# A change to a kernel

A Trainium2 kernel in raw Bass. Each change is traced through the code before it is run; then its result is given, and at the end why.

## The inputs

From the reference program:

~~~python
D_MODEL = 1024
BATCH = 1
SEQ = 512
DEPTH = 1
GRID_W = 64
CTX_LEN = 256
N_Q_HEADS = 8
N_KV_HEADS = 2
HEAD_DIM = 64
GROUP = N_Q_HEADS // N_KV_HEADS
ATTN_DIM = N_Q_HEADS * HEAD_DIM
KV_DIM = N_KV_HEADS * HEAD_DIM
CONV_DIM = D_MODEL - ATTN_DIM
MIX_DIM = ATTN_DIM + CONV_DIM
CONV_K = 3
OFF_K = ATTN_DIM
OFF_V = OFF_K + KV_DIM
OFF_B = OFF_V + KV_DIM
OFF_C = OFF_B + CONV_DIM
OFF_U = OFF_C + CONV_DIM
MIX_IN_DIM = OFF_U + CONV_DIM
D_FF = 2816
N_MOD = 9
ROPE_THETA = 10000.0
Q_BLOCK = 128
ATTN_SCALE = HEAD_DIM ** -0.5
EPS = 1e-6
D_MIX = D_MODEL
RET_HEADS = 4
RET_WIDTH = D_MIX // 2
RET_DK = RET_WIDTH // RET_HEADS
RET_DV = RET_WIDTH // RET_HEADS
GLA_HEADS = 4
GLA_WIDTH = D_MIX - RET_WIDTH
GLA_DV = GLA_WIDTH // GLA_HEADS
GLA_DK = GLA_DV // 2
GLA_RANK = 16
GLA_GATE_NORM = 16.0
CHUNK = 64
ROPE_BASE = 10000.0
N_KEYS = 128
N_EXPERTS = N_KEYS * N_KEYS
PEER_HEADS = 8
PEER_TOPK = 16
PEER_DQ = 256
PEER_BLOCK = 128
N_MOD_2 = 6
IN_COLS = sum(IN_SIZES)
def setup_inputs(seed=0):
    out = dict(first_inputs(seed))
    for name, value in second_inputs(seed + 1).items():
        if name != "x":
            out[name + "_2"] = value
    return out
def setup_inputs(seed=0):
    import zlib
    import numpy as np
    out = dict(_drawn_inputs(seed))
    spreads = {}
    factors = {'norm_ffn1': 4.836,
     'q_norm': 8.0,
     'k_norm': 8.0,
     'attn_out_norm': 3.888,
     'conv_out_norm': 3.896,
     'norm_ffn2': 5.283,
     'norm1_w_2': 5.11,
     'norm2_w_2': 4.561,
     'gla_gk_bias_f_2': 7.121,
     'gla_gk_bias_b_2': 7.716,
     'norm_f_w_2': 2.837}
    for name, (base, spread) in spreads.items():
        noise = np.random.default_rng([zlib.crc32(name.encode()), seed]).standard_normal(out[name].shape)
        drawn = base * np.exp(spread * noise) if base else spread * noise
        out[name] = __import__('jax').numpy.asarray(drawn.astype(out[name].dtype))
    for name, factor in factors.items():
        out[name] = (out[name] * factor).astype(out[name].dtype)
    return out
~~~

## The kernel

This version passes the check below. Parts that the changes do not touch are left out, as marked.

~~~python
from contextlib import ExitStack
import concourse.bass as bass
import numpy as np
from concourse import mybir
F32 = mybir.dt.float32
F32R = mybir.dt.float32r
U32 = mybir.dt.uint32
I32 = mybir.dt.int32
ALU = mybir.AluOpType
ACT = mybir.ActivationFunctionType
AX_X = mybir.AxisListType.X
ds = bass.ds
P = 128
D = 1024
# ... lines 15 to 17 left out
TC = T + C
# ... lines 19 to 23 left out
TILE = KD * P
SLOT = 4096
# ... lines 26 to 28 left out
MOD_COLS = 4 * P
# ... lines 30 to 36 left out
RET_SCALE = 128 ** -0.5
GLA_SCALE = 64 ** -0.5
CHUNK = 64
NCH = T // CHUNK
# ... lines 41 to 47 stand in the diff
for _name, _n in (("tokens", 6), ("ffn1_in", 44), ("ffn1_out", 16), ("q", 4), ("k", 1), ("v", 1), ("gb", 4), ("vT", 1),
                  ("gc", 4), ("u", 4), ("rope_q", 4), ("rope_k", 1), ("kdup", 2), ("scores", 32),
                  ("mix_out", 8), ("ffn2_in", 22), ("ffn2_out", 8), ("tokens2", 2), ("rq", 4), ("rk", 4),
                  ("rv", 8), ("rg", 4), ("gq", 2), ("gk", 2), ("gv", 8), ("gg", 4), ("lr", 1),
                  ("rope_r", 8), ("decay", 4), ("ret", 24), ("gla0", 9), ("gla1", 9), ("w_out", 8),
                  ("peer_q", 16), ("keys", 2), ("peer_s", 8), ("xb", 4), ("xtok", 4), ("rows", 2)):
    UNIT[_name] = _at
# ... lines 55 to 72 left out
ROWS = {}
# ... lines 74 to 82 left out
CONST = {}
# ... lines 84 to 89 left out
N_CONST = _at
# ... lines 91 to 97 left out
def constants():
    t = np.zeros((P, N_CONST), np.float32)
    def put(name, value):
        at, n = CONST[name]
# ... lines 102 to 126 left out
    for name, dim, place in (("pairs", HD, (p % 64) // 2), ("halves", 128, p % 64)):
        n = dim // 4
        inv = (np.float32(10000.0) ** (-np.arange(n, dtype=np.float32) / n)).astype(np.float32)
        ang = np.concatenate([(tok // 64).astype(np.float32)[:, None] * inv,
                              (tok % 64).astype(np.float32)[:, None] * inv], 1).T
        rope += [np.cos(ang)[place], np.sin(ang)[place]]
    dist = np.arange(N_DIST)[None, :] - 384 - p[:, None]
    return {"const": t, "dist": dist.astype(np.float32), "rope": np.concatenate(rope, 1).astype(np.float32)}
def grouped(inputs):
    out = {}
    for name in ("w_ada", "w_mod_2"):
# ... lines 138 to 143 stand in the diff
            return ctx.enter_context(nc.sbuf_tensor(name, [parts, cols], dt))
        def sb_split(name, cols):
            at = -(-nc.sbuf_base // 32) * 32
            return sb(name, cols), nc.alloc_sbuf_tensor_at(name + "_parts", [P, cols], F32R, offset=at)
        def pb(name, shape):
            return ctx.enter_context(nc.psum_tensor(name, shape, F32))
        def sem(name):
            return ctx.enter_context(nc.semaphore(name))
        acc = pb("acc", [P, 4, 512])
# ... lines 153 to 155 left out
        cst = sb("cst", N_CONST)
        resid = sb("resid", KD * TC)
        hid, hid_parts = sb_split("hid", 2 * KD * TC)
        wring, wring_parts = sb_split("wring", 2 * SLOT)
        modw = sb("modw", 2 * TILE)
        arena, arena_parts = sb_split("arena", 17148)
# ... lines 162 to 166 left out
        squares = sb("squares", 2 * TC)
        rstd = sb("rstd", TC)
        tmp = sb("tmp", TC)
# ... lines 170 to 174 left out
        modrows = sb("modrows", MOD_COLS)
        def c_(name, parts=P):
            at, n = CONST[name]
            return cst[0:parts, at:at + n]
        def v_(name, j=0, n=1):
            at = ROWS[name][0] + j
            return vec[:, at:at + n]
        ident, ones = c_("ident"), c_("ones")
# ... lines 183 to 205 left out
        def hi(at, *shape):
            n = int(np.prod(shape))
            v = hid[:, at:at + n]
            if len(shape) == 2:
                return v.rearrange("p (a b) -> p a b", a=shape[0])
            if len(shape) == 3:
                return v.rearrange("p (a b c) -> p a b c", a=shape[0], b=shape[1])
            return v
# ... lines 214 to 228 left out
        gq = modw[:, 0:2 * T].rearrange("p (a t) -> p a t", a=2)
        lr = modw[0:32, 2 * T:2 * T + TC]
        dist, cos_halves, sin_halves = hi(0, N_DIST), hi(1152, T), hi(1664, T)
        DX, DC = hi(3072, 2, N_DX), hi(4864, 2, N_DC)
        la = hi(6144, 2 * 2, TC).rearrange("p (d a) t -> p d a t", d=2)
        retP = hi(9216, 2, T)
        gG, gE, gkt, gS = ar(6144, 2, TC), ar(7680, 2, TC), ar(9216, 2, T), ar(10240, 2, NCH, P)
        gla_decay = dec[:, 48:64].rearrange("p (a c) -> p a c", a=2)
# ... lines 237 to 260 stand in the diff
        tok_loaded, tok2_loaded = sem("tok_loaded"), sem("tok2_loaded")
        const_loaded, vec_loaded = sem("const_loaded"), sem("vec_loaded")
        dist_loaded, keys_loaded = sem("dist_loaded"), sem("keys_loaded")
        w_loaded = [sem(f"w_loaded{i}") for i in range(W_RING)]
        w_high, w_ready = sem("w_high"), sem("w_ready")
        f_loaded = [sem(f"f_loaded{i}") for i in range(2)]
# ... lines 267 to 273 stand in the diff
        rows_zeroed, vec_turned, vec_ready, cond_ready = sem("rows_zeroed"), sem("vec_turned"), sem("vec_ready"), sem("cond_ready")
        sq_ready, sq_used, rstd_ready = sem("sq_ready"), sem("sq_used"), sem("rstd_ready")
        h_scaled, h_ready, x1_ready = sem("h_scaled"), sem("h_ready"), sem("x1_ready")
        silu_ready = sem("silu_ready")
        dve_step, act_step = sem("dve_step"), sem("act_step")
        normed = sem("normed")
        copied = sem("copied")
        negmax_ready, exp_ready, prob_ready = sem("negmax_ready"), sem("exp_ready"), sem("prob_ready")
        probT_ready, probT_act, probT_dve = sem("probT_ready"), sem("probT_act"), sem("probT_dve")
        o_ready, o_copied = sem("o_ready"), sem("o_copied")
        mods_ready, conv_ready = sem("mods_ready"), sem("conv_ready")
        pairs_loaded, halves_loaded = sem("pairs_loaded"), sem("halves_loaded")
        decay_abs, decay_exp, la_ready, ln_ready = sem("decay_abs"), sem("decay_exp"), sem("la_ready"), sem("ln_ready")
        dist_arg, dist_exp, dist_done = sem("dist_arg"), sem("dist_exp"), sem("dist_done")
# ... lines 288 to 297 stand in the diff
        out_stored, inv_ready = sem("out_stored"), sem("inv_ready")
        block = ctx.enter_context(nc.Block())
        class Tally:
            def __init__(self):
                self.sq = self.job = self.step = 0
        def pairs(eng, steps, body, first=0):
            for s in range(first):
                body(s // 2, s % 2)
            if steps // 2 > first // 2:
# ... lines 307 to 311 left out
        def emptied(eng, u):
            eng.wait_ge(acc_free[u % 2], u // 2 + CREDIT)
        @block.tensor
        def _(pe):
# ... lines 316 to 381 left out
                nc.tensor.matmul(bank, c_("zero"), cst[:, 0:512], start=True, stop=True)
# ... lines 383 to 389 left out
            def ffn_in(name, width, halves, h_before, mods=False):
# ... lines 391 to 393 left out
                def step(i, blk):
                    for q in range(units):
                        sub, hf = q // halves, q % halves
                        u0 = base + q
                        b = 2 * (u0 % 2)
                        pe.wait_ge(acc_free[u0 % 2], i * halves + (u0 // 2 + 1))
                        for m in range(2):
# ... lines 401 to 403 left out
                            for k in range(KD):
                                if isinstance(i, int) and q == 0 and m == 0:
                                    pe.wait_ge(h_ready, h_before + k + 1)
                                at = slice(hf * width, (hf + 1) * width)
# ... lines 408 to 419 left out
            def ffn_out(name, width, halves, ff, uses, mods=False):
                base = UNIT[name]
                def step(i, p):
                    pe.wait_ge(f_loaded[p], i * 32 + (uses * 128 + 32))
                    for hf in range(halves):
                        u0 = base + p * halves + hf
                        b = 2 * (u0 % 2)
                        pe.wait_ge(acc_free[u0 % 2], i * halves + (u0 // 2 + 1))
                        for f in range(FT):
                            mm = product(acc[:, b, 0:width], Wf[:, p, f, :],
                                         ff[:, f, hf * width:(hf + 1) * width], f, FT - 1)
                        mm.then_inc(acc_ready, 1)
                    if mods:
                        mod_later(p, i + OUT_HALVES // 2, 1, i * 32 + 16 * (2 * FT + p + 1), stage=2 if isinstance(i, int) else 0)
# ... lines 434 to 565 left out
            for u in range(4):
                b = begin(UNIT["decay"] + u)
                at = (u // 2) * 256 + (u % 2) * P
# ... lines 569 to 596 left out
            for d in range(2):
# ... lines 598 to 608 left out
                for pr in range(2):
                    for hh in range(2):
                        h, at = 2 * pr + hh, pr * P + hh * 64
# ... lines 612 to 615 left out
                for pr in range(2):
                    b = begin(base + 3 + pr)
                    for c in range(NCH):
                        rows = slice(64 * (c % 2), 64 * (c % 2) + 64)
                        for hh in range(2):
                            h, at = 2 * pr + hh, pr * P + hh * 64
# ... lines 622 to 625 left out
                def gla_out(h):
                    emptied(pe, base + 5 + h)
                    for r in range(4):
                        nc.tensor.matmul(banks[h][:, r * P:(r + 1) * P], gv[:, r, h * P:(h + 1) * P],
                                         gP[:, h % 2, r * P:(r + 1) * P], start=(d == 0 and r == 0), stop=False,
                                         skip_group_check=True)
# ... lines 632 to 673 left out
            for t in range(4):
# ... lines 675 to 679 left out
                mm.then_inc(acc_ready, 1)
            for t in range(4):
                b = begin(UNIT["xtok"] + t)
                for j in range(KD):
                    mm = nc.tensor.transpose(acc[:, b + j // 4, (j % 4) * P:(j % 4 + 1) * P], x_[:, j, t * P:(t + 1) * P], ident)
                mm.then_inc(acc_ready, 1)
            pe.wait_ge(rowsrc_ready, 16)
            for w in range(2):
                b = begin(UNIT["rows"] + w)
                for j in range(KD):
                    mm = nc.tensor.matmul(acc[:, b + j // 4, (j % 4) * P:(j % 4 + 1) * P], rowsrc[:, (w * KD + j), :],
                                          ident, start=True, stop=True)
# ... lines 692 to 714 stand in the diff
            def link(ins):
                n.step += 1
                ins.then_inc(act_step, 1)
                act.wait_ge(act_step, n.step)
            def run(o, i, func, **kw):
                return nc.scalar.activation(o, i, func, **kw)
            def unit(u):
                act.wait_ge(acc_ready, u + 1)
                return 2 * (u % 2)
            def wide(b, cols=1024):
                return acc[:, b:b + 2, :].rearrange("p a n -> p (a n)")[:, 0:cols]
            def halves(o):
                return o.rearrange("p (a t) -> p a t", a=2)
            def stat(tiles, t, source, used=0, meanwhile=()):
                for j in range(tiles):
                    if n.sq >= 2:
                        act.wait_ge(sq_used, n.sq - 1)
                    run(sq[:, n.sq % 2, 0:t], source(j), ACT.Square).then_inc(sq_ready, 1)
# ... lines 733 to 764 left out
            def silus(name, width, halves, mods=False):
                base, s0, units = UNIT[name], TILE_OF[name], 2 * halves
                def step(i, w=None):
                    for q in range(units):
                        u0 = base + q
                        act.wait_ge(acc_ready, i * units + (u0 + 1))
                        run(sg[:, u0 % 2, 0:width], acc[:, 2 * (u0 % 2), 0:width], ACT.Silu).then_inc(silu_ready, 1)
                        if q % halves == halves - 1 and not (isinstance(i, int) and i == FT // 2 - 1):
                            for m in range(2):
                                high_part(s0 + W_RING + 2 * (q // halves) + m, i)
                        if mods:
                            group, source = i * 2 + (FIRST_GROUPS + (q + 1) // 2), w
                            if isinstance(i, int):
                                source = a["w_ada"] if group < ADA_GROUPS else a["w_mod_2"]
                            if source is a["w_mod_2"]:
                                group = group - ADA_GROUPS
                            mod_load(source, group, (q + 1) % 2, i * units + (FIRST_HALVES + q + 1))
# ... lines 782 to 795 left out
            at, rows = ROWS["conv_w"]
            act.dma_start(rows1[at:at + rows, :], a["conv_w"].rearrange("l k (j q) -> (l k j) q", q=P)).then_inc(vec_loaded, 16)
            for name in ("q_norm", "k_norm"):
                for hf in range(2):
                    at = ROWS[name][0]
# ... lines 801 to 835 left out
            def take(name, t, o, func=ACT.Copy, cols=T):
                u = UNIT[name] + t
                b = unit(u)
                src = acc[:, b, 0:T] if cols == T else acc[:, b:b + 2, 0:HALF]
                run(o, src, func).then_inc(acc_free[u % 2], 1)
# ... lines 841 to 869 left out
            for step in range(32 + 4):
# ... lines 871 to 885 left out
                if step >= 7 and (step - 7) % 4 == 0 or step == 35:
                    h = (step - 7) // 4
                    act.wait_ge(o_ready, h + 1)
                    rows = slice(64 * (h % 2), 64 * (h % 2) + 64)
                    run(mixT[rows, h // 2, :], misc[rows, :], ACT.Copy).then_inc(o_copied, 1)
            def heads(j):
                act.wait_ge(o_copied, 8)
                return mixT[:, j, :]
# ... lines 894 to 972 left out
            for h in range(4):
                def head(j, h=h):
                    act.wait_ge(o_copied, 9 + h)
                    return rq[:, h, :]
# ... lines 977 to 998 left out
            for h in range(4):
                act.wait_ge(gla_o, 4 + h + 1)
                run(og[:, h, :], banks[h], ACT.Copy).then_inc(o_copied, 1)
# ... lines 1002 to 1004 left out
            for h in range(4):
                def head(j, h=h):
                    act.wait_ge(o_copied, 13 + h)
                    return og[:, h, :]
                stat(1, T, head, 17 + h)
# ... lines 1010 to 1013 left out
            behind("w_out")
            shift(4, hi512r, lo512, ADA_TILES + 3 * KD, T, 3)
            for t in range(16):
# ... lines 1017 to 1028 stand in the diff
            for w, dst in enumerate((g2row, nfrow)):
# ... lines 1030 to 1060 stand in the diff
            n = Tally()
            V = nc.vector
            def link(ins):
                n.step += 1
                ins.then_inc(dve_step, 1)
                dve.wait_ge(dve_step, n.step)
            def unit(u):
                dve.wait_ge(acc_ready, u + 1)
                return 2 * (u % 2)
            def free(ins, u):
                ins.then_inc(acc_free[u % 2], 1)
            def wide(b, cols=1024):
                return acc[:, b:b + 2, :].rearrange("p a n -> p (a n)")[:, 0:cols]
# ... lines 1074 to 1078 left out
            def scale(norm, high, low, part, t, tile):
                kinds = ((0, 0, T), (1, T, TC))[:1 if t == T else 2]
                for j in range(KD + 1):
                    if j < KD:
                        for c, lo, up_to in kinds:
                            ins = V.scalar_tensor_tensor(low[:, j, lo:up_to], x_[:, j, lo:up_to], gain[:, norm, j, c:c + 1], rstd[:, lo:up_to],
                                                         ALU.mult, ALU.mult)
                        ins.then_inc(h_scaled, 1)
                    if j >= 1:
                        dve.wait_ge(h_high, 8 * norm + j)
                        for c, lo, up_to in kinds:
                            ins = V.scalar_tensor_tensor(part[:, j - 1, lo:up_to], low[:, j - 1, lo:up_to],
# ... lines 1091 to 1095 left out
            def modulation(stage, first, last, gain_of, half_of):
# ... lines 1097 to 1100 left out
                for norm, name, tile in gain_of:
                    ins = V.scalar_tensor_tensor(gain[:, norm], mod[:, tile:tile + KD, :], 1.0,
# ... lines 1103 to 1110 left out
            def swiglu(name, width, sides, done, mods=False):
                units, base = 2 * sides, UNIT[name]
                def step(i):
                    for q in range(units):
                        u0 = base + q
                        sub, hf = q // sides, q % sides
                        dve.wait_ge(silu_ready, i * units + (done + q + 1))
                        free(V.tensor_tensor(arena[:, ds(i * 2 * width * sides + (sub * sides + hf) * width, width)],
                                             sg[:, u0 % 2, 0:width], acc[:, 2 * (u0 % 2) + 1, 0:width], ALU.mult), u0)
                        if mods and q % 2 == 1:
                            mod_rows(misc[:, :], i * 2 + (FIRST_GROUPS + q // 2))
# ... lines 1122 to 1124 left out
            def residual(name, sides, ffn, mods=False):
                base = UNIT[name]
                def step(i, p):
                    for hf in range(sides):
                        u0 = base + p * sides + hf
                        dve.wait_ge(acc_ready, i * 2 * sides + (u0 + 1))
                        at, b = 0, 2 * (u0 % 2)
                        parts = [(0, 0, T)] if sides == 1 else [(0, 0, HALF)] if hf == 0 else [(0, HALF, T), (1, T, TC)]
                        for kind, lo, hi_ in parts:
                            x1 = resid[:, ds(i * 2 * TC + (p * TC + lo), hi_ - lo)]
                            ins = V.scalar_tensor_tensor(x1, acc[:, b, at:at + hi_ - lo],
                                                         halfg[:, ds(i * 4 + (16 * ffn + 2 * p + kind), 1)], x1,
                                                         ALU.mult, ALU.add)
                            at += hi_ - lo
                        free(ins, u0)
                    if mods and p == 1:
                        mod_rows(misc[:, :], i + OUT_HALVES // 2)
# ... lines 1142 to 1190 left out
            for t in range(5):
                width, dst = (T, qT[:, t, :]) if t < 4 else (TC, kT)
# ... lines 1193 to 1266 left out
            def take(name, t, o, src):
                u = UNIT[name] + t
                b = unit(u)
                free(V.tensor_copy(o, src(b)), u)
# ... lines 1271 to 1318 left out
            for d in range(2):
# ... lines 1320 to 1344 left out
                for pr in range(2):
                    if d == 0:
                        G4 = chunks(gG[:, pr, 0:T])
                        V.tensor_tensor(chunks(gE[:, pr, 0:T]), G4[:, :, CHUNK - 1:CHUNK].to_broadcast([P, NCH, CHUNK]), G4, ALU.subtract)
                        ins = V.tensor_tensor(gE[:, pr, T:TC], gG[:, pr, TC - 1:TC].to_broadcast([P, C]), gG[:, pr, T:TC], ALU.subtract)
                    else:
                        ins = V.tensor_tensor(gE[:, pr, :], gG[:, pr, :], la[:, d, pr, :], ALU.subtract)
# ... lines 1352 to 1361 left out
                for pr in range(2):
                    u = base + 3 + pr
                    b = unit(u)
                    for i in range(NCH - 1):
                        c = order[i]
                        ins = V.scalar_tensor_tensor(gS[:, pr, order[i + 1], :], gS[:, pr, c, :], gla_decay[:, pr, c:c + 1],
# ... lines 1368 to 1390 left out
            scale(4, hi512r, lo512, lo512r, T, ADA_TILES + 3 * KD)
            for t in range(1, 16, 2):
                take("peer_q", t, pq[:, t, :], lambda b: acc[:, b, :])
            for g in range(2):
                take("keys", g, kTr[:, 8 * g:8 * g + 8, :], lambda b: wide(b).rearrange("p (j n) -> p j n", j=8))
            for g in range(2):
                emptied(dve, UNIT["keys"] + g)
            for w in range(2):
# ... lines 1399 to 1498 stand in the diff
            def low_part(s, turn=0):
                pool.wait_ge(w_high, turn * W_RING + (s + 1))
                p, cols = s % W_RING, 32 if s == TILE_OF["w_out"] - 1 else P
                nc.gpsimd.tensor_tensor(Wlor[:, p, :, 0:cols], Wlo[:, p, :, 0:cols], Whir[:, p, :, 0:cols],
                                        ALU.subtract).then_inc(w_ready, 1)
            rounds = (TILE_OF["w_out"] - 1) // W_RING
            with pool.Fori(0, rounds) as turn:
                for s in range(W_RING):
# ... lines 1507 to 1534 stand in the diff
            def features(w):
                return w.rearrange("(k p) n -> p k n", p=P)
            def tile_load(s, w, col, cols=P, free=None):
                if free is None:
                    free = TILE_FREE[s]
                if not isinstance(free, int) or free > 0:
                    sp.wait_ge(acc_ready, free)
                sp.dma_start(Wlo[:, s % W_RING, :, 0:cols], features(w)[:, :, ds(col, cols)]).then_inc(w_loaded[s % W_RING], 16)
# ... lines 1543 to 1548 left out
                def step(i):
                    for f in range(2):
                        for m in range(2):
                            s = s0 + 2 * f + m
                            free = TILE_FREE[s] if isinstance(i, int) else i * 2 * halves + (UNIT[name] + (f - 1) * halves)
                            tile_load(s, w, i * 256 + (f * P + m * FF), free=free)
# ... lines 1555 to 1558 left out
                def step(i, p):
                    it = i * 2 + p
                    if isinstance(i, int):
                        sp.wait_ge(acc_ready, UNIT[name])
                    else:
                        sp.wait_ge(acc_ready, it * units + (UNIT[name] - units))
                    for m in range(2):
                        f = slice(11 * m, 11 * m + 11)
                        sp.dma_start(Wf[:, p, f, :], w.rearrange("(f p) n -> p f n", p=P)[:, f, ds(it * P, P)]).then_inc(f_loaded[p], 16)
# ... lines 1568 to 1572 left out
            for name in ("c", "c_ctx", "norm_ffn1", "norm_mix", "attn_out_norm", "conv_out_norm", "norm_ffn2",
                         "final_norm", "c_2", "c_ctx_2", "norm1_w_2", "norm2_w_2", "norm_f_w_2",
                         "gla_gk_bias_f_2", "gla_gk_bias_b_2"):
                at, rows = ROWS[name]
# ... lines 1577 to 1583 left out
            sp.wait_ge(acc_ready, UNIT["rope_q"])
            sp.dma_start(hid[:, 0:2 * T], a["rope"][:, 0:2 * T]).then_inc(pairs_loaded, 16)
            stage_load("mix_out", a["w_mix_out"][0])
            sp.wait_ge(acc_ready, UNIT["ffn2_in"])
            for r in range(2):
                sp.dma_start(tok2[:, r, :], a["ctx_2"][0][r * P:(r + 1) * P, :]).then_inc(tok2_loaded, 16)
# ... lines 1590 to 1592 left out
            sp.wait_ge(acc_ready, UNIT["rope_r"])
            sp.dma_start(hid[:, 1152:1152 + 2 * T], a["rope"][:, 2 * T:4 * T]).then_inc(halves_loaded, 16)
            sp.dma_start(dist, a["dist"]).then_inc(dist_loaded, 16)
            stage_load("w_out", a["w_out_2"][0])
            sp.wait_ge(acc_ready, UNIT["w_out"] + 1)
            for m, name in enumerate(("peer_k1_2", "peer_k2_2")):
                sp.dma_start(knat.rearrange("p (h m) n -> p h m n", m=2)[:, :, m, :],
                             a[name][0].rearrange("h n d -> n h d")).then_inc(keys_loaded, 16)
# ... lines 1601 to 1614 stand in the diff
    out = nc.dram_tensor("out", (1, T, D), F32, kind="ExternalOutput").ap()
    build(nc, aps, out)
    result = run_bass_kernel_spmd(nc, [arrays], core_ids=[0])
    return result.results[0]["out"]
~~~

## The check

Each version is built for the chip and then run in the instruction-level simulator with its race detector on. The run must end, and the outputs must be finite and agree with the reference within bounds. A version can fail by a data race, a semaphore race, a deadlock, NaN or inf, wrong values, a read of memory that it has not written, or a refusal by the build. The simulator fills memory that was never written with NaN and refuses most reads of bytes that still belong to an earlier tile.

## Change 1, to the kernel above

~~~diff
--- before.py
+++ after.py
@@ -41,7 +41,10 @@
 GATE_NORM = 16.0
 PEER_H, PEER_K, N_KEYS = 8, 16, 128
 SLOTS = PEER_H * PEER_K
-RING = 8
+N_HEADS = 4 * PEER_H
+N_PICKS = N_HEADS * PEER_K
+BATCH = 4
+SEARCH_PARTS = 14
 CREDIT = 2
 UNIT = {}
 _at = 0
@@ -138,6 +141,8 @@
         w = np.asarray(inputs[name])
         out[name] = w.reshape(KD, P, -1, MOD_COLS).transpose(2, 1, 0, 3).reshape(-1, P, KD * MOD_COLS)
     return out
+def expert_rows(inputs):
+    return np.concatenate([np.asarray(inputs["peer_down_2"])[0], np.asarray(inputs["peer_up_2"])[0]], 1)
 def build(nc, a, out):
     with ExitStack() as ctx:
         def sb(name, cols, dt=F32, parts=P):
@@ -237,24 +242,27 @@
         gkd, gkd_tok, gqz, gP = hi(0, 2, TC), hi(1536, 6, 256), hi(3072, 4, T), hi(5120, 2, T)
         og = hi(10240, 4, T)
         pq, s_all, xb = ar(0, 16, T), ar(8192, 4, 2048), ar(0, 4, D)
-        down = wring[:, :].rearrange("p (s n) -> p s n", s=RING)
-        up = [arena[:, 4096 + D * i:4096 + D * (i + 1)] for i in range(4)] + [hid[:, 6144 + D * i:6144 + D * (i + 1)] for i in range(4)]
+        pair = ([wring[:, 2 * D * i:2 * D * (i + 1)] for i in range(4)] + [arena[:, 4096 + 2 * D * i:4096 + 2 * D * (i + 1)] for i in range(2)]
+                + [modw[:, 0:2 * D]] + [hid[:, 4096 + 2 * D * i:4096 + 2 * D * (i + 1)] for i in range(3)]
+                + [resid[:, 2 * D * i:2 * D * (i + 1)] for i in range(1, 3)])
+        N_PAIRS, PAIRS_BEFORE_ROWS = len(pair), 7
         knat, kTr = hi(4096, 16, P), modw[:, 0:2048].rearrange("p (a n) -> p a n", a=16)
         xtok = hi(0, 4, D)
-        diag, rowsrc = hi(4096, 16, P), hi(4096, 16, P)
+        rowsrc = hi(4096, 16, P)
+        diag = ([squares[:, 1024 + P * i:1024 + P * (i + 1)] for i in range(4)] + [modrows[:, P * i:P * (i + 1)] for i in range(4)]
+                + [tmp[:, P * i:P * (i + 1)] for i in range(4)])
+        N_DIAG = len(diag)
         g2row, nfrow = resid[:, 0:D], resid[:, D:2 * D]
-        junk, fin = resid[:, 2 * D:3 * D], resid[:, 3 * D:4 * D]
         idx_all = squares[:, 0:512].bitcast(U32)
         g_all = squares[:, 512:1024]
         def pm(at, n):
             return hid[:, 10240 + at:10240 + at + n]
-        s_cur, s_less = pm(0, 256), pm(256, 256)
+        s_less = pm(256, 256)
         onehot = pm(512, 512)
         key_top, key_at = pm(1024, 32), pm(1056, 32).bitcast(U32)
         key_no, chosen = pm(1088, 32), pm(1120, 32)
         cand_at, cand_half = pm(1152, 16).bitcast(U32), pm(1168, 32).bitcast(U32)
         cand_no = pm(1200, 32)
-        stage = [pm(1232 + 16 * i, 16).bitcast(U32) for i in range(2)]
         p_top, p_exp, p_dot, p_act, p_w = (pm(1264 + 16 * i, 16) for i in range(5))
         p_neg, p_sum, p_inv, p_ssq, p_std, p_rstd = (pm(1344 + i, 1) for i in range(6))
         cand, cand_less = pm(1360, 256), pm(1616, 256)
@@ -267,7 +275,6 @@
         h_high, y_high, y_ready = sem("h_high"), sem("y_high"), sem("y_ready")
         mod_loaded = sem("mod_loaded")
         first_loaded = [sem(f"first_loaded{i}") for i in range(FIRST_HALVES)]
-        pool_go = sem("pool_go")
         mod_half_done, modrows_ready, mod_turned = sem("mod_half_done"), sem("modrows_ready"), sem("mod_turned")
         acc_ready = sem("acc_ready")
         acc_free = [sem(f"acc_free{i}") for i in range(2)]
@@ -288,10 +295,9 @@
         gla_arg, gla_exp, gla_kd, gla_qk = sem("gla_arg"), sem("gla_exp"), sem("gla_kd"), sem("gla_qk")
         gla_states, gla_o = sem("gla_states"), sem("gla_o")
         rowsrc_ready, tile_read, tile_done = sem("rowsrc_ready"), sem("tile_read"), sem("tile_done")
-        down_loaded = [sem(f"down_loaded{i}") for i in range(RING)]
-        up_loaded = [sem(f"up_loaded{i}") for i in range(RING)]
-        idx_ready, stage_ready = sem("idx_ready"), sem("stage_ready")
-        top_ready, p_exp_ready, topk_step, dve_go = sem("top_ready"), sem("p_exp_ready"), sem("topk_step"), sem("dve_go")
+        pair_loaded = [sem(f"pair_loaded{i}") for i in range(N_PAIRS)]
+        idx_ready = sem("idx_ready")
+        top_ready, p_exp_ready, topk_step = sem("top_ready"), sem("p_exp_ready"), sem("topk_step")
         dots_done, gelu_ready, weights_ready = sem("dots_done"), sem("gelu_ready"), sem("weights_ready")
         diag_ready, up_used = sem("diag_ready"), sem("up_used")
         ssq_ready, fstd_ready, fin_ready = sem("ssq_ready"), sem("fstd_ready"), sem("fin_ready")
@@ -692,23 +698,17 @@
                 mm.then_inc(acc_ready, 1)
             emptied(pe, UNIT["rows"])
             emptied(pe, UNIT["rows"] + 1)
-            for t in range(4):
-                b = 2 * (t % 2)
+            def weighted(n):
+                b, at = 2 * (n // SLOTS % 2), n % SLOTS
+                pe.wait_ge(diag_ready, n + 1)
+                for hf in range(2):
+                    mm = nc.tensor.matmul(acc[:, b + hf, :], diag[n % N_DIAG], pair[n % N_PAIRS][:, D + hf * 512:D + (hf + 1) * 512],
+                                          start=(at == 0), stop=(at == SLOTS - 1))
+                mm.then_inc(up_used, 1)
+            for t in range(4):
                 pe.wait_ge(tile_read, t + 1)
-                for hf in range(2):
-                    nc.tensor.matmul(acc[:, b + hf, :], c_("zero"), cst[:, 0:512], start=True, stop=False, skip_group_check=True)
-                with pe.Fori(0, PEER_H) as h:
-                    i = h + t * PEER_H
-                    for k in range(PEER_K):
-                        pe.wait_ge(diag_ready, i * PEER_K + (k + 1))
-                        pe.wait_ge(up_loaded[k % RING], i * 32 + (16 * (k // RING) + 16))
-                        for hf in range(2):
-                            mm = nc.tensor.matmul(acc[:, b + hf, :], diag[:, k, :], up[k % RING][:, hf * 512:(hf + 1) * 512],
-                                                  start=False, stop=False, skip_group_check=True)
-                        mm.then_inc(up_used, 1)
-                for hf in range(2):
-                    mm = nc.tensor.matmul(acc[:, b + hf, :], c_("zero"), cst[:, 0:512], start=False, stop=True, skip_group_check=True)
-                mm.then_inc(tile_done, 1)
+                for n in range(t * SLOTS, (t + 1) * SLOTS):
+                    weighted(n)
         @block.scalar
         def _(act):
             n = Tally()
@@ -1017,12 +1017,12 @@
                 if t % 2 == 0:
                     take("peer_q", t, pq[:, t, :])
                 ahead(TILE_OF["peer_q"] + t)
-            for u0 in range(0, 8, 2):
+            for u0 in range(8):
                 u = UNIT["peer_s"] + u0
                 b = unit(u)
-                run(s_all[:, u0 // 2, 0:1024], wide(b), ACT.Copy).then_inc(acc_free[u % 2], 1)
+                run(s_all[:, u0 // 2, 1024 * (u0 % 2):1024 * (u0 % 2) + 1024], wide(b), ACT.Copy).then_inc(acc_free[u % 2], 1)
             for name, dst in (("xb", xb), ("xtok", xtok)):
-                for t in range(0, 4, 2):
+                for t in range(4):
                     u = UNIT[name] + t
                     b = unit(u)
                     run(dst[:, t, :], wide(b), ACT.Copy).then_inc(acc_free[u % 2], 1)
@@ -1030,31 +1030,32 @@
                 u = UNIT["rows"] + w
                 b = unit(u)
                 run(dst, wide(b), ACT.Copy).then_inc(acc_free[u % 2], 1)
-            def softmax_exp(count):
-                act.wait_ge(top_ready, count)
+            def softmax_exp(i):
+                act.wait_ge(top_ready, i + 1)
                 run(p_exp, p_top, ACT.Exp, bias=p_neg, accum_out=p_sum).then_inc(p_exp_ready, 1)
-            def expert_weights(i):
-                act.wait_ge(dots_done, (i + 1) * PEER_K + RING)
-                run(p_act, p_dot, ACT.Gelu).then_inc(gelu_ready, 1)
-                act.wait_ge(weights_ready, i + 1)
-                for k in range(PEER_K):
-                    act.wait_ge(up_used, i * PEER_K + (k + 1))
-                    run(diag[:, k, :], ident, ACT.Copy, scale=p_w[:, k:k + 1]).then_inc(diag_ready, 1)
-            def expert_heads(first, last):
-                with act.Fori(first, last) as i:
-                    softmax_exp(i + 2)
-                    expert_weights(i)
+            def expert_weights(i, b):
+                part = slice(b * BATCH, (b + 1) * BATCH)
+                first = i * PEER_K + b * BATCH
+                act.wait_ge(dots_done, first + BATCH)
+                run(p_act[:, part], p_dot[:, part], ACT.Gelu).then_inc(gelu_ready, 1)
+                act.wait_ge(weights_ready, first // BATCH + 1)
+                for n in range(first, first + BATCH):
+                    if n >= N_DIAG:
+                        act.wait_ge(up_used, n - N_DIAG + 1)
+                    run(diag[n % N_DIAG], ident, ACT.Copy, scale=p_w[:, n % PEER_K:n % PEER_K + 1]).then_inc(diag_ready, 1)
             def final_std(t):
                 act.wait_ge(ssq_ready, t + 1)
                 run(p_std, p_ssq, ACT.Sqrt, scale=1.0 / D, bias=c_("eps")).then_inc(fstd_ready, 1)
+            softmax_exp(0)
             softmax_exp(1)
-            for t in range(4):
-                first = t * PEER_H
-                expert_heads(first, first + 1)
-                if t:
-                    final_std(t - 1)
-                expert_heads(first + 1, first + PEER_H - (t == 3))
-            expert_weights(4 * PEER_H - 1)
+            for i in range(N_HEADS):
+                for b in range(3):
+                    expert_weights(i, b)
+                if i + 2 < N_HEADS:
+                    softmax_exp(i + 2)
+                expert_weights(i, 3)
+                if i % PEER_H == 1 and i > PEER_H:
+                    final_std(i // PEER_H - 1)
             final_std(3)
         @block.vector
         def _(dve):
@@ -1399,100 +1400,183 @@
                 for j in range(KD):
                     col = mod[:, ADA_TILES + 5 * KD + j, 0:1] if w == 0 else v_("norm_f_w_2", j)
                     V.tensor_scalar(rowsrc[:, w * KD + j, :], ones, col, None, ALU.mult).then_inc(rowsrc_ready, 1)
-            for u0 in range(1, 8, 2):
-                take("peer_s", u0, s_all[:, u0 // 2, 1024:2048], wide)
-            TOPK_STEPS = 14
-            def topk(i):
-                done = [0]
-                def step(ins):
-                    done[0] += 1
-                    ins.then_inc(topk_step, 1)
-                    dve.wait_ge(topk_step, i * TOPK_STEPS + done[0])
-                    dve.sem_inc(dve_go, 1)
-                side = [slice(0, P), slice(P, 2 * P)]
-                step(V.tensor_copy(s_cur, arena[:, ds(i * 256 + 8192, 256)]))
+            def tops(i, part):
+                dve.wait_ge(topk_step, i * SEARCH_PARTS + part)
+            def side(i, m):
+                at = i % PEER_H * 256 + m * P
+                return s_all[:, i // PEER_H, at:at + P]
+            def side_less(m):
+                return s_less[:, m * P:(m + 1) * P]
+            def best_keys(i):
                 for m in range(2):
-                    ins = V.max(key_top[:, 16 * m:16 * m + 8], s_cur[:, side[m]])
-                step(ins)
+                    ins = V.max(key_top[:, 16 * m:16 * m + 8], side(i, m))
+                ins.then_inc(topk_step, 1)
+            def without_best_keys(i):
+                tops(i, 1)
                 for m in range(2):
-                    V.max_index(key_at[:, 16 * m:16 * m + 8], key_top[:, 16 * m:16 * m + 8], s_cur[:, side[m]])
-                    ins = V.match_replace(s_less[:, side[m]], key_top[:, 16 * m:16 * m + 8], s_cur[:, side[m]], -3e38)
-                step(ins)
+                    V.max_index(key_at[:, 16 * m:16 * m + 8], key_top[:, 16 * m:16 * m + 8], side(i, m))
+                    ins = V.match_replace(side_less(m), key_top[:, 16 * m:16 * m + 8], side(i, m), -3e38)
+                ins.then_inc(topk_step, 1)
+            def next_keys(i):
+                tops(i, 2)
                 for m in range(2):
-                    ins = V.max(key_top[:, 16 * m + 8:16 * m + 16], s_less[:, side[m]])
-                step(ins)
+                    ins = V.max(key_top[:, 16 * m + 8:16 * m + 16], side_less(m))
+                ins.then_inc(topk_step, 1)
+            def candidates(i):
+                tops(i, 3)
                 for m in range(2):
-                    V.max_index(key_at[:, 16 * m + 8:16 * m + 16], key_top[:, 16 * m + 8:16 * m + 16], s_less[:, side[m]])
-                step(V.tensor_tensor(cand.rearrange("p (a b) -> p a b", a=16), key_top[:, 0:16].unsqueeze(2).to_broadcast([P, 16, 16]),
-                                     key_top[:, 16:32].unsqueeze(1).to_broadcast([P, 16, 16]), ALU.add))
+                    V.max_index(key_at[:, 16 * m + 8:16 * m + 16], key_top[:, 16 * m + 8:16 * m + 16], side_less(m))
+                V.tensor_tensor(cand.rearrange("p (a b) -> p a b", a=16), key_top[:, 0:16].unsqueeze(2).to_broadcast([P, 16, 16]),
+                                key_top[:, 16:32].unsqueeze(1).to_broadcast([P, 16, 16]), ALU.add).then_inc(topk_step, 1)
+            def best_pairs(i):
+                tops(i, 4)
                 V.tensor_copy(key_no, key_at)
-                step(V.max(p_top[:, 0:8], cand))
+                V.max(p_top[:, 0:8], cand).then_inc(topk_step, 1)
+            def without_best_pairs(i):
+                tops(i, 5)
                 V.max_index(cand_at[:, 0:8], p_top[:, 0:8], cand)
-                step(V.match_replace(cand_less, p_top[:, 0:8], cand, -3e38))
-                step(V.max(p_top[:, 8:16], cand_less))
-                V.tensor_scalar(p_neg, p_top[:, 0:1], -1.0, None, ALU.mult).then_inc(top_ready, 1)
-                step(V.max_index(cand_at[:, 8:16], p_top[:, 8:16], cand_less))
+                V.match_replace(cand_less, p_top[:, 0:8], cand, -3e38).then_inc(topk_step, 1)
+            def next_pairs(i):
+                tops(i, 6)
+                V.tensor_scalar(p_neg, p_top[:, 0:1], -1.0, None, ALU.mult)
+                V.max(p_top[:, 8:16], cand_less).then_inc(top_ready, 1)
+                dve.sem_inc(topk_step, 1)
+            def places(i):
+                dve.wait_ge(top_ready, i + 1)
+                V.max_index(cand_at[:, 8:16], p_top[:, 8:16], cand_less).then_inc(topk_step, 1)
+            def halves_of_places(i):
+                tops(i, 8)
                 V.tensor_scalar(cand_half[:, 0:16], cand_at, 4, None, ALU.logical_shift_right)
-                step(V.tensor_scalar(cand_half[:, 16:32], cand_at, 15, None, ALU.bitwise_and))
-                step(V.tensor_copy(cand_no, cand_half))
-                pick = onehot.rearrange("p (k j) -> p k j", k=32)
-                step(V.tensor_tensor(pick, cand_no.unsqueeze(2).to_broadcast([P, 32, 16]),
-                                     c_("iota16").unsqueeze(1).to_broadcast([P, 32, 16]), ALU.is_equal))
+                V.tensor_scalar(cand_half[:, 16:32], cand_at, 15, None, ALU.bitwise_and).then_inc(topk_step, 1)
+            def numbers_of_places(i):
+                tops(i, 9)
+                V.tensor_copy(cand_no, cand_half).then_inc(topk_step, 1)
+            pick = onehot.rearrange("p (k j) -> p k j", k=32)
+            def one_hots(i):
+                tops(i, 10)
+                V.tensor_tensor(pick, cand_no.unsqueeze(2).to_broadcast([P, 32, 16]),
+                                c_("iota16").unsqueeze(1).to_broadcast([P, 32, 16]), ALU.is_equal).then_inc(topk_step, 1)
+            def picked_keys(i):
+                tops(i, 11)
                 for m in range(2):
                     half = pick[:, 16 * m:16 * m + 16, :]
                     ins = V.tensor_tensor(half, half, key_no[:, 16 * m:16 * m + 16].unsqueeze(1).to_broadcast([P, 16, 16]), ALU.mult)
-                step(ins)
-                step(V.tensor_reduce(chosen, pick, AX_X, ALU.add))
-                V.scalar_tensor_tensor(idx_all[:, ds(i * PEER_K, PEER_K)], chosen[:, 0:16], float(N_KEYS), chosen[:, 16:32],
+                ins.then_inc(topk_step, 1)
+            def key_numbers(i):
+                tops(i, 12)
+                V.tensor_reduce(chosen, pick, AX_X, ALU.add).then_inc(topk_step, 1)
+            def expert_numbers(i):
+                tops(i, 13)
+                V.scalar_tensor_tensor(idx_all[:, i * PEER_K:(i + 1) * PEER_K], chosen[:, 0:16], float(N_KEYS), chosen[:, 16:32],
                                        ALU.mult, ALU.add).then_inc(idx_ready, 1)
-                assert done[0] == TOPK_STEPS
+                dve.sem_inc(topk_step, 1)
             def softmax(i):
                 dve.wait_ge(p_exp_ready, i + 1)
-                dve.sem_inc(dve_go, 1)
                 V.reciprocal(p_inv, p_sum).then_inc(inv_ready, 1)
                 dve.wait_ge(inv_ready, i + 1)
-                V.tensor_scalar(g_all[:, ds(i * PEER_K, PEER_K)], p_exp, p_inv, None, ALU.mult)
-            def dots(t, i):
-                for s in range(PEER_K):
-                    dve.wait_ge(down_loaded[s % RING], i * 32 + 16 * (s // RING + 1))
-                    V.scalar_tensor_tensor(down[:, s % RING, :], down[:, s % RING, :], 1.0, xb[:, t, :], ALU.mult, ALU.mult,
-                                           accum_out=p_dot[:, s:s + 1]).then_inc(dots_done, 1)
-            def weights(i):
-                dve.wait_ge(gelu_ready, i + 1)
-                V.tensor_tensor(p_w, p_act, g_all[:, ds(i * PEER_K, PEER_K)], ALU.mult).then_inc(weights_ready, 1)
+                V.tensor_scalar(g_all[:, i * PEER_K:(i + 1) * PEER_K], p_exp, p_inv, None, ALU.mult)
+            def first_search(i):
+                best_keys(i)
+                without_best_keys(i)
+                next_keys(i)
+                candidates(i)
+                best_pairs(i)
+                without_best_pairs(i)
+                next_pairs(i)
+                places(i)
+                halves_of_places(i)
+                numbers_of_places(i)
+                one_hots(i)
+                picked_keys(i)
+                key_numbers(i)
+                expert_numbers(i)
+            def dot(i, s):
+                n = i * PEER_K + s
+                rows = pair[n % N_PAIRS][:, 0:D]
+                dve.wait_ge(pair_loaded[n % N_PAIRS], 16 * (n // N_PAIRS + 1))
+                V.scalar_tensor_tensor(rows, rows, 1.0, xb[:, i // PEER_H, :], ALU.mult, ALU.mult,
+                                       accum_out=p_dot[:, s:s + 1]).then_inc(dots_done, 1)
+            def weights(i, b):
+                part = slice(b * BATCH, (b + 1) * BATCH)
+                dve.wait_ge(gelu_ready, i * (PEER_K // BATCH) + b + 1)
+                V.tensor_tensor(p_w[:, part], p_act[:, part], g_all[:, i * PEER_K + b * BATCH:i * PEER_K + (b + 1) * BATCH],
+                                ALU.mult).then_inc(weights_ready, 1)
             def finish(t):
+                sum_, res = xb[:, t, :], xtok[:, t, :]
                 dve.wait_ge(tile_done, t + 1)
-                if t:
-                    dve.wait_ge(out_stored, t * 16)
-                V.tensor_tensor(fin, acc[:, 2 * (t % 2):2 * (t % 2) + 2, :].rearrange("p a n -> p (a n)"), g2row,
+                V.tensor_tensor(sum_, acc[:, 2 * (t % 2):2 * (t % 2) + 2, :].rearrange("p a n -> p (a n)"), g2row,
                                 ALU.mult).then_inc(tile_read, 1)
                 dve.wait_ge(tile_read, CREDIT + t + 1)
-                link(V.tensor_tensor(fin, fin, xtok[:, t, :], ALU.add))
-                V.scalar_tensor_tensor(junk, fin, 1.0, fin, ALU.mult, ALU.mult, accum_out=p_ssq).then_inc(ssq_ready, 1)
+                link(V.tensor_tensor(res, res, sum_, ALU.add))
+                V.scalar_tensor_tensor(sum_, res, 1.0, res, ALU.mult, ALU.mult, accum_out=p_ssq).then_inc(ssq_ready, 1)
                 dve.wait_ge(fstd_ready, t + 1)
                 link(V.reciprocal(p_rstd, p_std))
-                V.scalar_tensor_tensor(fin, fin, p_rstd, nfrow, ALU.mult, ALU.mult).then_inc(fin_ready, 1)
-            def heads(t, first, last):
-                with dve.Fori(t * PEER_H + first, t * PEER_H + last) as i:
-                    topk(i + 1)
-                    dots(t, i)
-                    softmax(i + 1)
-                    weights(i)
+                V.scalar_tensor_tensor(res, res, p_rstd, nfrow, ALU.mult, ALU.mult).then_inc(fin_ready, 1)
+            def head(i):
+                j = i + 2
+                more = j < N_HEADS
+                dot(i, 0)
+                if more:
+                    best_keys(j)
+                dot(i, 1)
+                if more:
+                    without_best_keys(j)
+                dot(i, 2)
+                if more:
+                    next_keys(j)
+                dot(i, 3)
+                if more:
+                    candidates(j)
+                weights(i, 0)
+                dot(i, 4)
+                if more:
+                    best_pairs(j)
+                dot(i, 5)
+                if more:
+                    without_best_pairs(j)
+                dot(i, 6)
+                if more:
+                    next_pairs(j)
+                dot(i, 7)
+                if more:
+                    places(j)
+                weights(i, 1)
+                dot(i, 8)
+                if more:
+                    halves_of_places(j)
+                dot(i, 9)
+                if more:
+                    numbers_of_places(j)
+                dot(i, 10)
+                if more:
+                    one_hots(j)
+                dot(i, 11)
+                if more:
+                    picked_keys(j)
+                weights(i, 2)
+                dot(i, 12)
+                if more:
+                    key_numbers(j)
+                dot(i, 13)
+                if more:
+                    expert_numbers(j)
+                dot(i, 14)
+                if more:
+                    softmax(j)
+                dot(i, 15)
+                weights(i, 3)
             emptied(dve, UNIT["peer_s"])
-            topk(0)
-            for name, dst in (("xb", xb), ("xtok", xtok)):
-                for t in range(1, 4, 2):
-                    take(name, t, dst[:, t, :], wide)
+            emptied(dve, UNIT["peer_s"] + 1)
+            first_search(0)
+            softmax(0)
+            first_search(1)
+            softmax(1)
             for w in range(2):
                 emptied(dve, UNIT["rows"] + w)
-            softmax(0)
-            for t in range(4):
-                heads(t, 0, 1)
-                if t:
-                    finish(t - 1)
-                heads(t, 1, PEER_H - (t == 3))
-            dots(3, 4 * PEER_H - 1)
-            weights(4 * PEER_H - 1)
+            for i in range(N_HEADS):
+                head(i)
+                if i % PEER_H == 1 and i > PEER_H:
+                    finish(i // PEER_H - 1)
             finish(3)
         @block.gpsimd
         def _(pool):
@@ -1507,28 +1591,20 @@
                     low_part(s, turn)
             for s in range(rounds * W_RING, N_TILES):
                 low_part(s)
-            pool.sem_inc(dots_done, RING)
-            pool.sem_inc(up_used, PEER_K)
-            with pool.Fori(0, 2 * PEER_H) as pair:
-                for p in range(2):
-                    i = pair * 2 + p
-                    pool.wait_ge(idx_ready, i + 1)
-                    pool.sem_inc(pool_go, 1)
-                    nc.gpsimd.tensor_copy(stage[p], idx_all[:, ds(i * PEER_K, PEER_K)]).then_inc(stage_ready, 1)
-                    pool.wait_ge(stage_ready, i + 1)
-                    pool.sem_inc(pool_go, 1)
-                    for s in range(PEER_K):
-                        pool.wait_ge(dots_done, i * PEER_K + (s + 1))
-                        pool.sem_inc(pool_go, 1)
-                        nc.gpsimd.indirect_dma_start(down[:, s % RING, :], None, a["peer_down_2"][0],
-                                                     bass.IndirectOffsetOnAxis(ap=stage[p][:, s:s + 1], axis=0)
-                                                     ).then_inc(down_loaded[s % RING], 16)
-                    for s in range(PEER_K):
-                        pool.wait_ge(up_used, i * PEER_K + (s + RING + 1))
-                        pool.sem_inc(pool_go, 1)
-                        nc.gpsimd.indirect_dma_start(up[s % RING], None, a["peer_up_2"][0],
-                                                     bass.IndirectOffsetOnAxis(ap=stage[p][:, s:s + 1], axis=0)
-                                                     ).then_inc(up_loaded[s % RING], 16)
+            def gather(n):
+                if n % PEER_K == 0:
+                    pool.wait_ge(idx_ready, n // PEER_K + 1)
+                if n >= N_PAIRS:
+                    pool.wait_ge(up_used, n - N_PAIRS + 1)
+                nc.gpsimd.indirect_dma_start(pair[n % N_PAIRS], None, a["peer_rows"],
+                                             bass.IndirectOffsetOnAxis(ap=idx_all[:, n:n + 1], axis=0)
+                                             ).then_inc(pair_loaded[n % N_PAIRS], 16)
+            for n in range(N_PICKS):
+                if n == 4:
+                    pool.wait_ge(acc_ready, UNIT["peer_s"] + 8)
+                if n == PAIRS_BEFORE_ROWS:
+                    pool.wait_ge(acc_ready, UNIT["rows"] + 2)
+                gather(n)
         @block.sync
         def _(sp):
             sp.sem_inc(tile_read, CREDIT)
@@ -1601,14 +1677,16 @@
             stage_load("peer_q", a["peer_w_q_2"][0])
             for t in range(4):
                 sp.wait_ge(fin_ready, t + 1)
-                sp.dma_start(out[0][t * P:(t + 1) * P, :], fin).then_inc(out_stored, 16)
+                sp.dma_start(out[0][t * P:(t + 1) * P, :], xtok[:, t, :]).then_inc(out_stored, 16)
             sp.wait_ge(out_stored, 4 * 16)
 def kernel(**inputs):
     import concourse.bacc as bacc
     from concourse.bass_utils import run_bass_kernel_spmd
     nc = bacc.Bacc("TRN2", target_bir_lowering=False, num_devices=1)
     arrays, aps = {}, {}
-    for name, value in {**inputs, **constants(), **grouped(inputs)}.items():
+    for name, value in {**inputs, **constants(), **grouped(inputs), "peer_rows": expert_rows(inputs)}.items():
+        if name in ("peer_down_2", "peer_up_2"):
+            continue
         value = np.ascontiguousarray(value)
         arrays[f"in_{name}"] = value
         aps[name] = nc.dram_tensor(f"in_{name}", value.shape, mybir.dt.from_np(value.dtype), kind="ExternalInput").ap()
~~~

### Trace

1. Hunks, in order.
- Constants: `RING` goes; `N_HEADS`=32, `N_PICKS`=512, `BATCH`=4, `SEARCH_PARTS`=14 come.
- `expert_rows` joins the down and up tables into rows of 2048.
- Buffers: `down`, `up`, `junk`, `fin`, `s_cur`, `stage` go. `pair` has 12 slots in wring, arena, modw, hid and resid. `diag` has 12 slots in squares, modrows and tmp.
- Semaphores: `pool_go`, `dve_go`, `stage_ready`, `down_loaded`, `up_loaded` go; `pair_loaded[12]` comes.
- PE: the Fori loop and zero matmuls become unrolled `weighted(n)`.
- ACT: takes every peer_s, xb and xtok unit; the expert weights go in batches of four.
- DVE: the search is split into 14 parts interleaved with dots; `finish` works in xb and xtok.
- Pool: one gather per pick, with no index copy.
- SP: stores from xtok. Host: passes `peer_rows`.

2. Slots of `pair`. wring has 2*4096 = 8192 columns, four slots of 2048. The arena slots are 4096..8191; `pq` is `ar(0, 16, T)`, 0..8191. modw has 2*TILE = 2048 columns, one slot, holding `kTr`. The hid slots are 4096..10239, over `rowsrc` at 4096..6143; `pm` starts at 10240. The resid slots are 2048..6143 of KD*TC = 6144. Is any slot filled while its old content is still read? Gathers 0 to 3 wait on `idx_ready`, which DVE raises after `emptied(dve, UNIT["peer_s"])`, hence after the PE work of peer_q. Gather 4 waits `acc_ready, UNIT["peer_s"] + 8`, so pq and kTr have been read. Gather 7 waits `UNIT["rows"] + 2`, so rowsrc and the transposes of `x_` are finished. Those waits protect the printed uses.

3. Reuse of `pair`. Gather 12 waits `up_used` 1, raised by the PE's second matmul of pick 0. That matmul follows `diag_ready` 1, which follows `weights_ready` 1, `gelu_ready` 1, `dots_done` 4, and so DVE's wait on `pair_loaded[0]` >= 16. PE has no direct wait on `pair_loaded`, yet this chain orders its read of columns D..2D after the whole DMA. The counts per slot are 16, 32, and so on with one DMA in flight, which is what the Trainium skill's DMA page asks of a slot semaphore. In the middle, n=100 uses slot 4 and waits 16*9 = 144; at the end, n=511 uses slot 7 and waits 16*43 = 688. These agree with the fill counts.

4. `diag`. Squares columns 1024..1535 fit 2*TC = 1536, beside `idx_all` 0..511 and `g_all` 512..1023. modrows has 512 columns, tmp 768. ACT at n=12 waits `up_used` 1 before overwriting slot 0. For `p_w`, `weights(1, 0)` waits `gelu_ready` 5, and ACT issues that Gelu behind the diag copies of head 0 in its strict FIFO. That closes the reuse of `p_w`.

5. Search counts. Does `dve.sem_inc(topk_step, 1)` in `next_pairs` let a wait through early? `tops(i, 6)` has already passed, so the value goes 6 to 7, and `places` makes 8 on completion. `tops(i, 8)` needs both. `places` itself waits `top_ready` i+1 for `p_top` and `cand_less`. `expert_numbers` passes 13, and its sem_inc makes 14, so head 1 starts from 14 and `tops(1, 1)` asks 15. No foreign increment can meet these waits.

6. Softmax buffers. Can `best_pairs(j)` overwrite `p_top` while ACT still reads it? `softmax(j-1)` on DVE has waited for `p_exp_ready` j before that. ACT's `softmax_exp(j)` waits `top_ready` j+1, behind DVE's use of `p_exp` for j-1. Nothing overlaps. `softmax_exp(i+2)` on ACT stands before `expert_weights(i, 3)`, while DVE issues `next_pairs(j)` after dot 6, before batch 3. No cycle arises there.

7. `s_all`, xb and xtok. ACT now fills all of them. DVE's first two searches read `s_all[:, 0]`, after emptied of peer_s and peer_s+1. Before the head loop it waits until both rows units are emptied. ACT copies those after xb and xtok, so later readers are covered.

8. PE accumulation. For t=0, n=0..127, b=0; `start=(at == 0)` on each of two banks and `stop` at n=127. Each bank holds a single group, so `first_mm` clears nothing of another group. t=1 uses banks 2 and 3. With `tile_read` credited 2 by SP, t=0 and t=1 proceed; t=2 waits for 3, which needs `finish(0)`.

9. Completion of a tile. The removed block ended with `mm.then_inc(tile_done, 1)` after its closing zero matmuls. What raises it now? `weighted` ends with `mm.then_inc(up_used, 1)`, and the loop body is only `pe.wait_ge(tile_read, t + 1)` and `weighted(n)`. The next line is `@block.scalar`. The ACT, DVE, Pool and SP hunks contain no increment of `tile_done` either. Yet `finish(t)` still begins with `dve.wait_ge(tile_done, t + 1)`.

10. Following the wait. DVE runs heads 0 to 9. At i=9, `i % PEER_H == 1 and i > PEER_H` holds, and `finish(0)` waits `tile_done` >= 1 with the value at 0. ACT finishes `expert_weights(9, 3)` and enters `final_std(0)`, which waits `ssq_ready` 1, raised only later in `finish(0)`. PE completes n=159, the last pick of head 9, then waits `diag_ready` 161. Pool may issue up to n=171, then waits `up_used` 161. SP waits `fin_ready` 1. Every engine is parked; no printed increment can release one.

11. The left-out lines might in principle hold another increment of `tile_done`. The old counting, one per tile from PE against `t + 1`, leaves no need for one: an extra would have let `finish` read an unfinished bank in the passing kernel.

12. The remaining edits. The `finish` buffers are dead by then: at head 9, `xb[:, 0]` has served its last dot in head 7. Matmul operands are fp32 in SBUF, and the output is 512 fp32, one bank. The indirect gather comes from GpSimd with uint32 offsets. Nothing here fails earlier.

13. Weighing: the reuse of slots and the search order close on printed waits. The lost `tile_done` increment stops DVE at `finish(0)` on every schedule, before any output store. The forecast is a deadlock.

Verdict before the run: it deadlocks (chance of passing: 3 in 100).

### Result

The version deadlocked.

~~~text
DeadlockException: Deadlock detected!
simulate(): machine quiescent with 55 timeline(s) still parked — deadlock:
  core 0 I-12250: parked on SemWait { wait: SyncWait { sync_type: semaphore, id: 174, ant_name: Some("tile_done"), wait_mode: sem_ge_imm, wait_value: Some(1), wait_reg: None }, receive_overhead_ns: 7 }
  core 0 I-14841: parked on SemWait { wait: SyncWait { sync_type: semaphore, id: 195, ant_name: Some("up_used"), wait_mode: sem_ge_imm, wait_value: Some(161), wait_reg: None }, receive_overhead_ns: 8 }
  core 0 I-16600: parked on SemWait { wait: SyncWait { sync_type: semaphore, id: 198, ant_name: Some("fin_ready"), wait_mode: sem_ge_imm, wait_value: Some(1), wait_reg: None }, receive_overhead_ns: 0 }
[cut]
~~~

## Trying a fix

Step 9 found this fault. The first message line is DVE in `finish(0)`, waiting for `tile_done` 1; `up_used` 161 is Pool's gather 172, `fin_ready` 1 is SP's. The list is cut. `up_used` already counts finished picks, so DVE can wait for `(t + 1) * SLOTS`.

~~~diff
--- before.py
+++ after.py
@@ -1504,5 +1504,5 @@
             def finish(t):
                 sum_, res = xb[:, t, :], xtok[:, t, :]
-                dve.wait_ge(tile_done, t + 1)
+                dve.wait_ge(up_used, (t + 1) * SLOTS)
                 V.tensor_tensor(sum_, acc[:, 2 * (t % 2):2 * (t % 2) + 2, :].rearrange("p a n -> p (a n)"), g2row,
                                 ALU.mult).then_inc(tile_read, 1)
~~~

PE raises `up_used` once per pick, on the second bank's matmul, so 128 closes tile 0 and 512 closes tile 3. At head 9 the diagonals of head 7 are issued, so `finish(0)` can pass and release `tile_read` for tile 2. Later increments follow the counted ones on PE, so no count is ambiguous. What remains is code never reached before: the reused `xb` and `xtok` buffers, the later tiles and the final values. Chance of passing: 85 in 100.

The patched version passed the check.

The run confirms that `up_used` at `(t + 1) * SLOTS` releases `finish` for all four tiles and that the final values agree; it was not run on a chip. The patch cures the fault and gives nothing up: DVE waits for exactly the tile's last pick, with the batches and overlap of change 1 kept. In the printed lines `tile_done` is now only declared, so its `sem("tile_done")` can go as well.

## Why change 1 failed

The rule comes from the code: a `wait_ge` for a count above a semaphore's value never passes if nothing increments that semaphore. Before the change, `mm.then_inc(tile_done, 1)` on the tile's closing zero matmul protected the read of `acc` in `finish(t)`. The second matmul of a tile's last pick now marks that point: the Trainium skill's PSUM page says matmuls complete in program order. A chip would hang too, as the same wait has no increment there (not run).

The trace in hindsight. The trace's forecast of a deadlock was right. Step 9 decided it, by asking which line still raises `tile_done`, and step 10 followed the stop to the other engines correctly.

Step 12 is false in "The `finish` buffers are dead by then": that holds for `xb[:, 0]`, last read by a dot in head 7, but `xtok[:, t, :]` is live, being the residual operand of `V.tensor_tensor(res, res, sum_, ALU.add)`.

Step 11 guessed about left-out lines; the parked `tile_done` wait settles that no hidden increment released it. Step 2 relied on the unprinted definition of `x_`. The patched version kept the other changes, so the check found no fault in the slot reuse and search order, though no run tested either alone.

To carry over. When a rewrite removes a block that increments a semaphore, look for every remaining wait on that semaphore and name the line that still raises it to the awaited value.
